# A change to a kernel

A Trainium2 kernel in raw Bass. Each change is traced through the code before it is run; then its result is given, and at the end why.

## The inputs

From the reference program:

~~~python
D_MODEL = 1024
BATCH = 1
SEQ = 256
DEPTH = 2
CHUNK = 64
Q_BLOCK = 128
HEAD_DIM = 64
N_HEADS_FOX = 6
N_HEADS_SB = 5
N_HEADS_DSA = 5
W_FOX = N_HEADS_FOX * HEAD_DIM
W_SB = N_HEADS_SB * HEAD_DIM
W_DSA = N_HEADS_DSA * HEAD_DIM
KV_LATENT = 128
N_IDX_HEADS = 4
IDX_DIM = 64
TOPK_MAX = 256
ROPE_THETA = 500000.0
ROPE_DIM = HEAD_DIM // 4
D_FF = 2816
N_BRANCH = 3
EPS = 1e-6
D_IN = 3 * W_FOX + N_HEADS_FOX + 3 * W_SB + W_DSA + KV_LATENT + N_IDX_HEADS * IDX_DIM + IDX_DIM + N_IDX_HEADS + N_BRANCH * D_MODEL
GRID_W = 64
CTX_LEN = 256
N_MOD = 9
NA_HEADS = 8
NA_HEAD_DIM = 64
NA_WIDTH = NA_HEADS * NA_HEAD_DIM
NA_KH = 8
NA_KW = 16
POOL_WINDOWS = (2, 4, 8, 16)
POOL_GROUPS = len(POOL_WINDOWS)
POOL_WIDTH = D_MODEL - NA_WIDTH
POOL_GROUP_DIM = POOL_WIDTH // POOL_GROUPS
EVEN_IN_WIDTH = 3 * NA_WIDTH + POOL_WIDTH
EVEN_MIX_WIDTH = NA_WIDTH + POOL_WIDTH
CONV_WIDTH = D_MODEL
CONV_K = 3
N_EVEN = (DEPTH + 1) // 2
N_ODD = DEPTH // 2
RMS_EPS = 1e-6
NEG_INF = -1e30
def setup_inputs(seed=0):
    out = dict(first_inputs(seed))
    for name, value in second_inputs(seed + 1).items():
        if name != "x":
            out[name + "_2"] = value
    return out
def setup_inputs(seed=0):
    import zlib
    import numpy as np
    out = dict(_drawn_inputs(seed))
    spreads = {}
    factors = {'g_kv_latent': 6.521,
     'g_idx_k': 2.759,
     'g_ffn2': 3.691,
     'mod_b_2': 3.161,
     'norm_g_2': 3.961,
     'na_rpb_2': 8.0,
     'final_g_2': 2.828}
    for name, (base, spread) in spreads.items():
        noise = np.random.default_rng([zlib.crc32(name.encode()), seed]).standard_normal(out[name].shape)
        drawn = base * np.exp(spread * noise) if base else spread * noise
        out[name] = jnp.asarray(drawn.astype(out[name].dtype))
    for name, factor in factors.items():
        out[name] = (out[name] * factor).astype(out[name].dtype)
    return out
~~~

## The kernel

This version passes the check below. Parts that the changes do not touch are left out, as marked.

~~~python
from contextlib import ExitStack
import concourse.bass as bass
import numpy as np
from concourse import mybir
ALU = mybir.AluOpType
ACT = mybir.ActivationFunctionType
F32 = mybir.dt.float32
F32R = mybir.dt.float32r
AX_X = mybir.AxisListType.X
P = 128
SEQ = 256
NB = SEQ // P
D = 1024
DC = D // P
# ... lines 15 to 17 left out
DEPTH = 2
EPS = 1e-6
HD = 64
HF, HS, HX = 6, 5, 5
# ... lines 22 to 24 left out
NEG = -1e30
UNIT = 2048
RING = 3
QA, KA, VA, FA = 0, 384, 768, 1152
QB, KB, VB = 1158, 1478, 1798
QC, CKV, QI, KI, WI, GATES = 2118, 2438, 2566, 2822, 2886, 2890
NPJ = GATES
# ... lines 32 to 40 stand in the diff
def constants():
    i = np.arange(P)
    parts = []
    def add(name, a):
        a = np.asarray(a, np.float32)
        full = np.zeros((P, a.shape[1]), np.float32)
        full[:a.shape[0]] = a
        at = sum(p.shape[1] for p in parts)
        CONSTS[name] = (at, a.shape[1])
        parts.append(full)
# ... lines 51 to 64 left out
    add("window", np.tile(np.where(ok, 0.0, NEG), (2, 1)))
# ... lines 66 to 83 left out
def program(nc, t, out):
    with ExitStack() as ctx:
        made = {}
        def sem(name):
            if name not in made:
                made[name] = ctx.enter_context(nc.semaphore(name))
            return made[name]
        def sb(name, shape, dt=F32):
            return ctx.enter_context(nc.sbuf_tensor(name, shape, dt))
        ps = ctx.enter_context(nc.psum_tensor("ps", [P, 8, 512], F32))
        raw = sb("raw", [P, RING, UNIT])
        whi = sb("whi", [P, RING, UNIT], F32R)
        wlo = sb("wlo", [P, RING, UNIT], F32R)
        X = sb("X", [P, NB, D])
        C = sb("C", [P, NB, D])
        HThi = sb("HThi", [P, DC + 1, SEQ], F32R)
# ... lines 100 to 108 left out
        work = sb("work", [P, 4096])
        modc = sb("modc", [P, DEPTH, NMOD * DC, 2])
        CT = sb("CT", [P, DC, 32])
        mrow = C[:, 0, 0:512]
        def cc(name, rows=P):
            at, n = CONSTS[name]
            return cst[0:rows, at:at + n]
        ident, ones = cc("ident"), cc("ones").broadcast_to([P, P])
# ... lines 117 to 120 left out
        PJ = arena[:, W0:W0 + 2 * NPJ].rearrange("p (b n) -> p b n", b=NB)
        GT = arena[:, W0 + 2 * NPJ:].rearrange("p (b n) -> p b n", b=NB)
        TT = arena[:, 0:20 * 256].rearrange("p (c t) -> p c t", c=20)
# ... lines 124 to 127 left out
        pool_units = []
        whole_units = set()
# ... lines 130 to 137 left out
        def phase(kind, **kw):
            phases.append(dict(kind=kind, **kw))
        x_writes = [0, 0]
        def ffn(w_gu, w_down, x, rstd=None, gate=None):
# ... lines 142 to 150 left out
        def wide_group(w, n0, n, evac):
            us = []
            for k0 in (0, 4):
                u = add_unit((kn(w, k0, 4, n0, n), 0, 4, n, P))
                us.append((u, [(k0 + c, P, c * n) for c in range(4)]))
            return us, n, evac
        rst = small[:, 464:492]
        scrap = small[:, 492:493]
        eps = small[:, 493:494]
        unit_rms = [work[:, 3584 + b * P:3584 + (b + 1) * P] for b in range(NB)]
# ... lines 161 to 195 stand in the diff
                               for at, n in ((QA, HF * HD), (QB, HS * HD), (QC, HX * HD)) for c in range(0, n, P)])
            gs = []
            for n0 in (0, 512):
                for r, (name, rows) in enumerate((("w_up_fox", HF * HD), ("w_up_sb", HS * HD), ("w_up_dsa", HX * HD))):
                    w = t[name][l]
                    full = rows // P
                    parts = [(kn(w, 0, full, n0, 512), 0, full, 512, P)]
                    ks = [(3 * r + c, P, c * 512) for c in range(full)]
                    if rows % P:
                        parts.append((kn1(w, full * P, rows % P, n0, 512), full * 512, 1, 512, rows % P))
# ... lines 206 to 211 left out
            rstd = norm(X, vcols("g_ffn2", l * DC))
# ... lines 213 to 218 left out
        for l in range(DEPTH):
# ... lines 220 to 225 left out
            if l == 0:
                w = t["even_w_in_2"][0]
                phase("dense", after_norm=True,
                      groups=[wide_group(w, n0, 512, ("copy", [PJ[:, b, n0:n0 + 512] for b in range(NB)]))
                              for n0 in range(0, 2048, 512)])
                norm(C, mcols(l, 4, 1), mcols(l, 3, 1))
                phase("dense", after_norm=True,
                      groups=[wide_group(w, n0, 512, ("copy", [GT[:, b, n0 - 512:n0] for b in range(NB)]))
# ... lines 234 to 242 stand in the diff
                phase("beside_end")
                phase("turn", src=[[work[:, 2048 + b * 512 + k * P:2048 + b * 512 + (k + 1) * P] for b in range(NB)]
                                   for k in range(4)])
                wo = t["even_w_out_2"][0]
            else:
                w = t["conv_w_in_2"][0]
                phase("dense", after_norm=True,
                      groups=[wide_group(w, n0, 512, ("copy", [GT[:, b, n0:n0 + 512] for b in range(NB)]))
                              for n0 in range(0, 3072, 512)])
                phase("conv")
# ... lines 253 to 265 left out
        for n, ph in enumerate(phases):
            first_unit.append(u)
            if ph["kind"] == "beside":
                steps = ph["steps"]
# ... lines 270 to 279 left out
        def open_phase(e, eng, n):
            if n and not phases[n]["kind"] in ("norm", "ffn", "final") and not phases[n].get("after_norm"):
                for o in ("pe", "act", "dve"):
                    if o != e:
                        eng.wait_ge(sem(f"phases_{o}"), n)
        def taker(eng):
            seen = {}
            def take(name, n=1):
                seen[name] = seen.get(name, 0) + n
# ... lines 289 to 295 stand in the diff
                    if (m // 2) % 2 == odd:
                        take("heads_turned", behind)
# ... lines 298 to 304 stand in the diff
            return copy_turned
        def linker(eng, name):
            n = [0]
            def link(i):
                n[0] += 1
                i.then_inc(sem(name), 1)
                eng.wait_ge(sem(name), n[0])
            return link
        def regions(u):
            return [(P, 0, UNIT)] if units[u] is None else [(rows, at, at + c * n) for _, at, c, n, rows in units[u]]
# ... lines 315 to 331 left out
        def wait_lo(eng, u, lead=0):
            eng.wait_ge(s_lo, lead * RING + (nsplit(u) + 1))
            if u in pool_units:
                eng.wait_ge(s_lo_pool, pool_units.index(u) + 1)
# ... lines 336 to 344 left out
        class Splitter:
            def __init__(self, eng, fn):
                self.eng, self.fn, self.at = eng, fn, 0
            def upto(self, n):
                while self.at < min(n, NU):
                    self.fn(self.eng, self.at)
                    self.at += 1
        class Beside:
            def __init__(self, step):
                self.step, self.steps, self.at, self.pace = step, [], 0, {}
            def begin(self, steps, pace):
                self.steps, self.at, self.pace = steps, 0, pace
# ... lines 357 to 363 stand in the diff
                    self.step(st)
                self.at = min(self.at + n, len(self.steps))
        def written(eng, ph, b):
            if ph["writes"]:
                eng.wait_ge(sem("c_written" if ph["x"] is C else "x_written"), ph["writes"] - NB + b + 1)
            elif ph["x"] is C:
# ... lines 370 to 383 left out
        fl = small[:, 400:412].rearrange("p (b h) -> p b h", b=NB)
        fl2 = small[:, 412:424].rearrange("p (b h) -> p b h", b=NB)
        bfr = small[:, 424:430]
        g_latent, g_index, w_kv = work[:, 2304:2304 + P], work[:, 2432:2432 + HD], work[:, 2560:2560 + P]
        csum = small[:, 436:448].rearrange("p (b h) -> p b h", b=NB)
        score_add = work[:, 3584:4096].rearrange("p (b k) -> p b k", b=NB)
        csT = work[0:HF, 3328:3584]
# ... lines 391 to 418 left out
        def near_items():
            items = []
            for h in range(NA_H):
                for b in range(NB):
                    items.append(dict(q=TT[rows_of(h), h // 2, b * P:(b + 1) * P],
                                      k=[(TT[rows_of(h), 4 + h // 2, :], 0, SEQ), (TT[rows_of(h), 8 + h // 2, :], SEQ, SEQ)],
                                      adds=[(cc("flip8"), near_bias[2 * h + b], 0, SEQ), (ident, cc("window").unsqueeze(1).broadcast_to([P, 4, 64]), 0, SEQ)],
                                      n=2 * SEQ,
                                      v=[PJ[:, c, 1024 + HD * h:1024 + HD * (h + 1)] for c in range(NB)]
# ... lines 428 to 438 stand in the diff
            out.append([dup[:, 1, b, :] for b in range(NB)])
            return out
        def near_chunks():
            out = [[PJ[:, b, c:c + P] for b in range(NB)] for c in range(0, 1024, P)]
            return out + [[GT[:, b, c:c + P] for b in range(NB)] for c in range(0, 512, P)]
        SBW = SEQ + P
        sb_abs = work[:, 0:SBW]
        sb_L = [work[:, SBW * (1 + j):SBW * (2 + j)] for j in range(2)]
        sb_l1 = [work[:, SBW * (3 + j):SBW * (4 + j)] for j in range(2)]
        sb_ls = [work[:, SBW * (5 + j):SBW * (6 + j)] for j in range(2)]
# ... lines 449 to 458 left out
        def _(sp):
            sp.dma_start(cst[:], t["consts"]).then_inc(sem("consts_in"), 16)
            sp.dma_start(X[:], t["x"][0].rearrange("(b p) d -> p b d", p=P)).then_inc(sem("x_in"), 16)
            for src, chunk, row in t["vectors"]:
                sp.dma_start(work[row:row + src.shape[0], chunk * P:(chunk + 1) * P], src).then_inc(sem("vectors_in"), 16)
# ... lines 464 to 468 left out
            def load(u):
                free(u)
                for src, at, c, n, rows in units[u]:
# ... lines 472 to 474 left out
                    sp.dma_start(dst, src).then_inc(s_raw[u % RING], 16)
            def load_gu(ph, u, h, g0, lead=0):
                free(u, lead)
                src = ph["gu"].rearrange("(c p) (s n) -> p c s n", p=P, s=2)
                dst = raw[:, u % RING, :].rearrange("p (c s n) -> p c s n", c=4, s=2)
                for s in range(2):
                    sp.dma_start(dst[:, :, s, :], src[:, 4 * h:4 * h + 4, s, bass.ds(g0, GW)]).then_inc(s_raw[u % RING], 16)
# ... lines 482 to 486 left out
            for ph in phases:
# ... lines 488 to 503 left out
                elif ph["kind"] == "beside":
                    for _, us, j, _ in ph["steps"]:
                        load(us[j][0])
            sp.wait_ge(sem("out_written"), 16 * NB)
        @block.gpsimd
        def _(pool):
            def bcast(src):
                return src.partition_broadcast(P)
            def through(n):
                for o in ("pe", "act", "dve"):
                    pool.wait_ge(sem(f"phases_{o}"), n)
            for n, ph in enumerate(phases):
# ... lines 516 to 522 stand in the diff
                        nc.gpsimd.tensor_tensor(wlo[at], raw[at], whi[at].bitcast(F32), ALU.subtract).then_inc(s_lo_pool, 1)
                elif ph["kind"] == "prepare":
                    l = ph["l"]
                    through(n - 3)
                    pool.dma_start(bfr, bcast(t["b_forget"][l])).then_inc(sem("prep_in"), 16)
                    pool.dma_start(g_latent, bcast(t["g_kv_latent"][l])).then_inc(sem("prep_in"), 16)
                    pool.dma_start(g_index, bcast(t["g_idx_k"][l])).then_inc(sem("prep_in"), 16)
                    pool.dma_start(w_kv, t["w_kv_up"][l]).then_inc(sem("prep_in"), 16)
# ... lines 531 to 535 left out
                elif ph["kind"] == "near_turn":
                    through(n - 3)
                    rpb = t["na_rpb_2"]
                    for m in range(16):
                        h, b = m // 2, m % 2
                        for r in range(2):
                            rq = 2 * b + r
                            at = (h * 15 + 7 - rq) * 31 + 15 - 63
                            src = bass.AP(rpb.tensor, at, [[1, 64], [31, 4], [1, 64]])
                            pool.dma_start(near_bias[m][64 * r:64 * r + 64, :].rearrange("p (k c) -> p k c", k=4),
                                           src).then_inc(sem("near_in"), 16)
                    through(n - 1)
                    pool.dma_start(poolA.rearrange("p g s t -> p (g s t)"), t["pool_mats"]).then_inc(sem("pool_in"), 16)
                    pool.dma_start(poolW, t["pool_w_2"][0].rearrange("g p f -> p g f")).then_inc(sem("pool_in"), 16)
        @block.tensor
        def _(pe):
            take = taker(pe)
            def mm(o, lhsT, rhs, first=True, last=True):
                return nc.tensor.matmul(o, lhsT, rhs, start=first, stop=last)
            def three(o, lh, ll, wh, wl, first, last):
# ... lines 556 to 562 stand in the diff
                        take(freed[(m // 2) % 2])
                    for b, src in enumerate(blocks):
                        w = src.shape[-1]
                        i = nc.tensor.transpose(ps[0:w, bank, (m % 2) * SEQ + b * P:(m % 2) * SEQ + (b + 1) * P], src, ident)
                    if m % 2 or m == len(chunks) - 1:
                        i.then_inc(sem(done), 1)
                pairs = (len(chunks) + 1) // 2
                for m in range(max(0, pairs - 4), pairs):
                    take(freed[m % 2])
# ... lines 572 to 586 left out
            def beside_step(st):
                _, us, j, ev = st
# ... lines 589 to 593 left out
                last_mod[:] = [1] if ev[0] == "mod" else []
                if ev[0] == "mod":
                    pe.wait_ge(s_raw[r], 16 * raw_count(u))
                else:
                    wait_lo(pe, u)
                for m, (kc, rows, at) in enumerate(ks):
                    first, last = kc == 0, kc == DC - 1
                    if ev[0] == "mod":
# ... lines 602 to 610 stand in the diff
                    (row if ev[0] == "mod" else owed).append(1)
            last_mod = []
            beside = Beside(beside_step)
            def run_items(items, places=()):
                N = len(items)
                for n in range(N + 2):
                    if n < N:
# ... lines 618 to 648 left out
            def dense(ph, nx, nb):
                gs = ph["groups"]
                waits = gs[0][2][0] not in ("add", "addgate")
# ... lines 652 to 654 left out
                for g, (us, w, ev) in enumerate(gs):
# ... lines 656 to 658 left out
                    def part(u, ks, blocks):
                        wait_lo(pe, u)
                        r = u % RING
                        for kc, rows, at in ks:
                            first = u == us[0][0] and kc == ks[0][0]
# ... lines 664 to 693 left out
            def norm_turn(ph, b):
# ... lines 695 to 699 left out
                for half in range(2):
                    for k in range(4):
                        o = ps[:, 4 + 2 * b + half, k * P:(k + 1) * P]
                        src = ph["x"][:, b, (4 * half + k) * P:(4 * half + k + 1) * P]
# ... lines 704 to 787 left out
            for n, ph in enumerate(phases):
# ... lines 789 to 797 left out
                elif kind == "turn":
                    turn(ph["src"], "turned", ("turned_read", "turned_read"))
                elif kind == "ffn":
                    ffn(ph, follows(n), nb)
                elif kind == "dense":
                    dense(ph, follows(n), nb)
                elif kind == "beside":
                    beside.begin(ph["steps"], ph["pace"])
                elif kind == "beside_end":
                    beside.go()
# ... lines 808 to 830 stand in the diff
                        for h in range(HI):
                            i = mm(ps[:, 2 * b + h % 2, (h // 2) * SEQ:(h // 2) * SEQ + n_k],
                                   TT[rows_of(h), 16 + h // 2, b * P:(b + 1) * P], TT[rows_of(h), 18, 0:n_k])
                        i.then_inc(sem("index_dots"), 1)
                        beside.index(0, 1, 2, 3)
                elif kind == "softmax":
                    run_items(softmax_items(), [2 * HF])
                elif kind == "near_turn":
                    turn(near_chunks(), "heads_turned", ("heads_read_dve", "heads_read_act"))
                    pe.wait_ge(sem("pool_in"), 32)
                    for n_g in range(5):
# ... lines 842 to 846 left out
                        if n_g >= 1:
# ... lines 848 to 851 left out
                            mm(ps[:, 6 + g % 2, 0:SEQ], poolW[:, g, :], work[:, (g % 2) * SEQ:(g % 2 + 1) * SEQ]).then_inc(sem("pool_mapped"), 1)
# ... lines 853 to 856 left out
                elif kind == "stick":
                    def z(h):
# ... lines 859 to 861 left out
                        mm(Z[:, SEQ:SBW], k[:, P:SEQ], q[:, P:SEQ]).then_inc(sem("stick_z"), 1)
                    def acc(h):
                        take("stick_l1")
                        A, l1 = ps[:, 2 + h % 2, :], sb_l1[h % 2]
# ... lines 866 to 868 left out
                        mm(A[:, SEQ:SBW], cc("after"), l1[:, SEQ:SBW]).then_inc(sem("stick_acc"), 1)
                    def pv(h):
# ... lines 871 to 874 left out
                        mm(ps[:, 5, HD * h:HD * (h + 1)], a[:, SEQ:SBW], v[1], False, True).then_inc(sem("stick_pv"), 1)
# ... lines 876 to 898 left out
        def _(act):
            take = taker(act)
            link = linker(act, "act_chain")
            split = Splitter(act, split_hi)
            A = nc.scalar.activation
            copy_turned = turned_copier(act, take, lambda o, x: A(o, x, ACT.Copy), "heads_read_act")
            def hi_of_turned(dst, done, wait):
                for m in range(0, len(dst), 2):
# ... lines 907 to 910 left out
                    i.then_inc(sem(done), 1)
            def turn_dst(src, tile):
                return [(blocks[0].shape[-1], tile[0:blocks[0].shape[-1], m, :]) for m, blocks in enumerate(src)]
            def exps(items):
                for n, it in enumerate(items):
# ... lines 916 to 918 left out
                    A(prob[n % 2][:, 0:it["n"]], ps[:, n % 2, 0:it["n"]], ACT.Exp, bias=nmx[:, n:n + 1], scale=SCALE,
                      accum_out=rsum[:, n:n + 1]).then_inc(sem("item_exp"), 1)
                    beside.item(n)
                for n in (len(items), len(items) + 1):
                    beside.item(n)
                take("item_turned", min(2, len(items)))
            summed = []
            def gates():
# ... lines 927 to 941 stand in the diff
                written(act, ph, b)
                link(A(work[:, b * D:(b + 1) * D], ph["x"][:, b, :], ACT.Square, accum_out=ssq[:, b:b + 1]))
            def root(b):
                A(ssq2[:, b:b + 1], ssq[:, b:b + 1], ACT.Sqrt, scale=1.0 / D, bias=eps).then_inc(sem("root"), 1)
            def norm_block(ph, b):
                if ph["shift"] is not None:
                    square(ph, b)
                    root(b)
                for half in range(2):
# ... lines 951 to 958 left out
                    A(HThi[:, 4 * half:4 * half + 4, b * P:(b + 1) * P],
                      hf[:, 4 * half:4 * half + 4, b * P:(b + 1) * P], ACT.Copy).then_inc(sem("h_hi"), 1)
            def gate_copy(ph, half, bank, coef):
                take("gate_turned")
                A(gateB[:, half * 512:(half + 1) * 512], ps[:, bank, :], ACT.Copy, scale=coef).then_inc(sem("gate_read"), 1)
            for n, ph in enumerate(phases):
# ... lines 965 to 992 left out
                elif kind == "ffn":
                    split.upto(first_unit[n] + RING)
                    u0, n0 = ph["u0"], ph["f"] * GROUPS
                    def silu(lead):
                        act.wait_ge(s_used, lead * RING + (u0 + 2) if isinstance(lead, int) and lead == 0
                                    else lead * RING + (u0 + 1))
                        for b in range(NB):
                            scale = 1.0 if ph["rstd"] is None else ph["rstd"][:, b:b + 1]
                            A(sg[:, b, :], ps[:, b, 0:GW], ACT.Silu, scale=scale).then_inc(sem("ffn_silu"), 1)
                    def act_hi(lead, own=0):
                        act.wait_ge(sem("ffn_turned"), lead + (n0 + 1))
                        A(AT[own][0][:], ps[:, 2, :].rearrange("p (c t) -> p c t", c=2), ACT.Copy).then_inc(sem("ffn_act_hi"), 1)
# ... lines 1005 to 1028 left out
                elif kind == "dense":
# ... lines 1030 to 1035 left out
                    for g, (us, w, ev) in enumerate(ph["groups"]):
                        last = us[-1][0]
                        split.upto(last + (RING - 1 if follows(n) and g == len(ph["groups"]) - 1 else RING))
                        if ev[0] == "copy":
                            act.wait_ge(s_used, last + 1)
                            for b in range(NB):
                                scale = 1.0 if ph.get("rstd") is None else ph["rstd"][:, b:b + 1]
                                i = A(ev[1][b], ps[:, 2 * (g % 2) + b, 0:w], ACT.Copy, scale=scale)
                            i.then_inc(sem("group_read"), 1)
                    if follows(n):
                        norm_block(follows(n), 0)
                elif kind == "beside":
                    beside.begin(ph["steps"], ph["pace"])
                elif kind == "beside_end":
                    beside.go()
# ... lines 1051 to 1059 stand in the diff
                        A(work[:, at:at + P], PJ[:, b, CKV:CKV + P], ACT.Square, accum_out=ssq[:, b:b + 1])
                        i = A(work[:, at + P:at + P + HD], PJ[:, b, KI:KI + HD], ACT.Square, accum_out=ssq[:, 2 + b:3 + b])
# ... lines 1062 to 1072 stand in the diff
                    exps(near_items())
                elif kind == "near_turn":
                    copy_turned(near_chunks(), 1)
                    for g in range(4):
                        take("pool_scaled")
                        A(HThi[:, 4 + g, :], pool_out[g % 2], ACT.Copy).then_inc(sem("pool_hi"), 1)
                elif kind == "index":
# ... lines 1080 to 1087 left out
                elif kind == "stick":
# ... lines 1089 to 1094 left out
                    def weight(h):
# ... lines 1096 to 1098 left out
                        A(sb_a[h % 2], sb_a[h % 2], ACT.Exp).then_inc(sem("stick_exp"), 1)
# ... lines 1100 to 1109 left out
                elif kind == "conv":
                    for k in range(DC + 1):
                        if k < DC:
                            take("conv_turned")
                            link(A(conv_in[k % 2][:, 1:1 + SEQ], ps[:, k % 4, 0:SEQ], ACT.Copy))
                            A(conv_y[k % 2], conv_in[k % 2][:, 0:SEQ], ACT.Copy, scale=vcol("conv_w", k)).then_inc(sem("conv_tap"), 1)
                        if k:
                            take("conv_value")
                            A(HThi[:, k - 1, :], conv_out[(k - 1) % 2], ACT.Copy).then_inc(sem("conv_hi"), 1)
                close_phase("act", act)
        @block.vector
        def _(dve):
            take = taker(dve)
            link = linker(dve, "dve_chain")
            split = Splitter(dve, split_lo)
            V = nc.vector
            def lo_of_turned(src):
                for m in range(0, len(src), 2):
                    bank = (m // 2) % 4
                    take("turned_hi")
                    for j, blocks in enumerate(src[m:m + 2]):
                        rows = blocks[0].shape[-1]
# ... lines 1132 to 1134 left out
            copy_turned = turned_copier(dve, take, V.tensor_copy, "heads_read_dve")
            pv_seen = [0]
            def run_items(items, ys):
# ... lines 1138 to 1150 left out
                for n in range(N + 2):
                    if n < N:
                        take("item_scores")
                        link(V.reduce_max(mx[:, n:n + 1], ps[:, n % 2, 0:items[n]["n"]], AX_X))
                        V.tensor_scalar(nmx[:, n:n + 1], mx[:, n:n + 1], -SCALE, None, ALU.mult).then_inc(sem("item_max"), 1)
# ... lines 1156 to 1188 left out
            def add_bias():
                if pending:
                    _, l, k0 = pending.pop()
                    take("row_turned")
                    r = VEC_ROWS["mod_b"] + l * NMOD * DC + k0
                    rows = ps[:, 7, :].rearrange("p (k m r) -> p k r m", k=4, m=4)
                    link(V.tensor_reduce(four, rows[:, :, 0:2, :], AX_X, ALU.add))
                    V.tensor_tensor(modc[:, l, k0:k0 + 4, :], four,
                                    vec[:, r:r + 4].unsqueeze(2).broadcast_to([P, 4, 2]), ALU.add).then_inc(sem("beside_read"), 1)
            def beside_step(st):
                _, us, j, ev = st
# ... lines 1200 to 1206 left out
            beside = Beside(beside_step)
# ... lines 1208 to 1210 left out
            def norm_scale(ph, b):
                if ph["shift"] is not None:
                    rstd = rst[:, 2 * ph["k"]:2 * ph["k"] + 2]
                    link(inverse_root(rstd, b))
                    V.tensor_scalar(unit_rms[b], ident, rstd[:, b:b + 1], None, ALU.mult).then_inc(sem("rms_ready"), 1)
            def norm_parts(ph, b):
                if ph["shift"] is None:
                    for half in range(2):
                        take("h_turned")
                        V.tensor_tensor(hf[:, 4 * half:4 * half + 4, b * P:(b + 1) * P],
                                        ps[:, 4 + 2 * b + half, :].rearrange("p (k t) -> p k t", k=4),
                                        ph["gain"][:, 4 * half:4 * half + 4].unsqueeze(2).broadcast_to([P, 4, P]),
                                        ALU.mult).then_inc(sem("h_gained"), 1)
# ... lines 1224 to 1229 left out
                for half in range(2):
                    take("h_hi")
                    at = (slice(None), slice(4 * half, 4 * half + 4), slice(b * P, (b + 1) * P))
                    V.tensor_tensor(HTlo[at], hf[at], HThi[at].bitcast(F32), ALU.subtract).then_inc(sem("h_ready"), 1)
# ... lines 1234 to 1238 left out
            for n, ph in enumerate(phases):
# ... lines 1240 to 1242 left out
                if kind == "norm":
# ... lines 1244 to 1247 left out
                    if ph["shift"] is None:
                        rstd = rst[:, 2 * ph["k"]:2 * ph["k"] + 2]
# ... lines 1250 to 1252 left out
                        V.tensor_copy(rstd[:], rstd[:]).then_inc(sem("rstd_ready"), 1)
# ... lines 1254 to 1264 left out
                elif kind == "ffn":
# ... lines 1266 to 1280 left out
                                i = V.scalar_tensor_tensor(out=av[:, b, :], in0=ps[:, b, GW:2 * GW], scalar=ph["rstd"][:, b:b + 1],
                                                           in1=sg[:, b, :], op0=ALU.mult, op1=ALU.mult)
                        i.then_inc(sem("ffn_act"), 1)
                    def act_lo(lead, own=0):
                        dve.wait_ge(sem("ffn_act_hi"), lead + (n0 + 1))
                        V.tensor_tensor(AT[own][1][:], ps[:, 2, :].rearrange("p (c t) -> p c t", c=2), AT[own][0][:].bitcast(F32),
                                        ALU.subtract).then_inc(sem("ffn_act_lo"), 1)
# ... lines 1288 to 1302 left out
                    for b in range(NB):
# ... lines 1304 to 1308 left out
                        if ph["gate"]:
                            link(V.tensor_tensor(xn[:, b, :], y, gateB, ALU.mult))
                            V.tensor_tensor(x[:, b, :], x[:, b, :], xn[:, b, :], ALU.add).then_inc(sem(name), 1)
                        else:
                            V.scalar_tensor_tensor(out=x[:, b, :], in0=y, scalar=0.5, in1=x[:, b, :],
                                                   op0=ALU.mult, op1=ALU.add).then_inc(sem(name), 1)
# ... lines 1315 to 1321 left out
                elif kind == "dense":
# ... lines 1323 to 1325 left out
                    for g, (us, w, ev) in enumerate(ph["groups"]):
# ... lines 1327 to 1332 left out
                        if ev[0] == "merge":
                            _, r, n0 = ev
# ... lines 1335 to 1345 left out
                        elif ev[0] in ("add", "addgate"):
                            n0 = ev[1]
                            final = g == len(ph["groups"]) - 1
                            for b in range(NB):
# ... lines 1350 to 1354 left out
                                if ev[0] == "add":
                                    i = V.tensor_tensor(o, p, o, ALU.add)
                                else:
                                    gated = work[:, (P2 + b) * 512:(P2 + b + 1) * 512]
                                    link(V.tensor_tensor(gated, p, gateB[:, n0:n0 + 512], ALU.mult))
                                    i = V.tensor_tensor(o, o, gated, ALU.add)
                                if final:
                                    i.then_inc(sem("x_written"), 1)
                                    if follows(n):
# ... lines 1364 to 1371 stand in the diff
                        V.scalar_tensor_tensor(out=PJ[:, b, CKV:CKV + P], in0=PJ[:, b, CKV:CKV + P], scalar=ssq2[:, b:b + 1],
                                               in1=g_latent, op0=ALU.mult, op1=ALU.mult)
                        link(V.scalar_tensor_tensor(out=PJ[:, b, KI:KI + HD], in0=PJ[:, b, KI:KI + HD],
# ... lines 1375 to 1400 stand in the diff
                    for b in range(NB):
                        w = (b + 1) * P
                        take("index_relu")
                        for h in range(HI):
                            at = 1024 + b * 1024 + (h % 2) * 512 + (h // 2) * SEQ
                            r = work[:, at:at + w]
                            link(V.scalar_tensor_tensor(out=sc[:, 0:w], in0=r, scalar=PJ[:, b, WI + h:WI + h + 1],
                                                        in1=cc(f"chunks{b}") if h == 0 else sc[:, 0:w], op0=ALU.mult, op1=ALU.add))
                        left = work[:, 512:512 + w]
                        for r8 in range(TOPK // 8):
                            src = sc[:, 0:w] if r8 == 0 else left
# ... lines 1412 to 1419 left out
                elif kind == "near_turn":
                    copy_turned(near_chunks(), 0)
                    for n_g in range(6):
                        if n_g < 4:
                            g = n_g
                            take("pooled")
                            V.tensor_copy(work[:, (g % 2) * SEQ:(g % 2 + 1) * SEQ], ps[:, 4 + g % 2, 0:SEQ]).then_inc(sem("pooled_copied"), 1)
                        if 1 <= n_g < 5:
                            g = n_g - 1
                            take("pool_mapped")
                            V.tensor_scalar(pool_out[g % 2], ps[:, 6 + g % 2, 0:SEQ], vcol("pool_scale", g), None,
                                            ALU.mult).then_inc(sem("pool_scaled"), 1)
                        if n_g >= 2:
                            g = n_g - 2
                            take("pool_hi")
                            V.tensor_tensor(HTlo[:, 4 + g, :], pool_out[g % 2], HThi[:, 4 + g, :].bitcast(F32),
                                            ALU.subtract).then_inc(sem("pool_split"), 1)
                elif kind == "near":
                    run_items(near_items(), [([work[:, 2048 + b * 512:2048 + (b + 1) * 512] for b in range(NB)], 4, 0, NA_H)])
                elif kind == "stick":
                    before = cc("before")
                    def logs(h):
# ... lines 1442 to 1447 left out
                        V.tensor_tensor(l1[:, SEQ:SBW], l1[:, SEQ:SBW], before, ALU.mult).then_inc(sem("stick_l1"), 1)
                    def weight(h):
# ... lines 1450 to 1453 left out
                        V.tensor_tensor(a, ps[:, 2 + h % 2, 0:SBW], sb_ls[h % 2], ALU.add).then_inc(sem("stick_arg"), 1)
                        take("stick_exp")
                        V.tensor_tensor(a[:, 0:P], a[:, 0:P], before, ALU.mult)
                        V.tensor_tensor(a[:, SEQ:SBW], a[:, SEQ:SBW], before, ALU.mult).then_inc(sem("stick_a"), 1)
# ... lines 1458 to 1467 left out
                elif kind == "conv":
# ... lines 1469 to 1471 left out
                    for h in range(2):
                        c = 1024 + h * 512
                        V.tensor_tensor(GT[:, :, c:c + 512], GT[:, :, c:c + 512], GT[:, :, c + 1024:c + 1536],
                                        ALU.mult).then_inc(sem("conv_z"), 1)
                    for k in range(DC + 1):
                        if k < DC:
# ... lines 1478 to 1482 left out
                            V.tensor_tensor(conv_out[k % 2], ps[:, k % 4, SEQ:2 * SEQ], y, ALU.mult).then_inc(sem("conv_value"), 1)
                        if k:
                            take("conv_hi")
                            V.tensor_tensor(HTlo[:, k - 1, :], conv_out[(k - 1) % 2], HThi[:, k - 1, :].bitcast(F32),
                                            ALU.subtract).then_inc(sem("conv_split"), 1)
# ... lines 1488 to 1506 left out
        at, n = 0, ap.shape[0]
# ... lines 1508 to 1532 left out
~~~

## The check

Each version is built for the chip and then run in the instruction-level simulator with its race detector on. The run must end, and the outputs must be finite and agree with the reference within bounds. A version can fail by a data race, a semaphore race, a deadlock, NaN or inf, wrong values, a read of memory that it has not written, or a refusal by the build. The simulator fills memory that was never written with NaN and refuses most reads of bytes that still belong to an earlier tile.

## Change 1, to the kernel above

~~~diff
--- before.py
+++ after.py
@@ -32,9 +32,11 @@
 NA_H = 8
 NMOD = 9
 POOL_WORDS = 896
-BESIDE = ("GmmmGmmmmmmmmmmmmmmmGGGG", "GmGmGmmGmmGmGm", "mmmmmmmmmm")
-PACE = (dict(prepare=(2, 2), latent=2, heads=3, index=(1, 1, 1, 1), item=(1, 1), stick=1),
-        dict(prepare=(2, 2), latent=2, heads=3, index=(0, 1, 0, 1), item=(1, 0), stick=1),
+PJ_FIRST = ((CKV, NPJ), (1926, CKV))
+PJ_LATER = ((1414, 1926), (902, 1414), (390, 902), (0, 390))
+BESIDE = ("JmJJmJmGmmmmGmmmmmGGGG", "JmJJmJmGmmmmGmmmmmGGGG", "mmmmmmmmmm")
+PACE = (dict(prepare=2, latent=2, heads=2, index=(1, 1, 1, 1), rest=(2, 2), item=(1, 1, 1, 1, 1, 0), stick=1),
+        dict(prepare=2, latent=2, heads=2, index=(1, 1, 1, 1), rest=(2, 2), item=(1, 1, 1, 1, 1, 0), stick=1),
         dict(item=(1, 1)))
 SCALE = HD ** -0.5
 CONSTS = {}
@@ -161,35 +163,35 @@
         def vcols(name, k):
             r = VEC_ROWS[name] + k
             return vec[:, r:r + DC]
-        def numbered(order, **begin):
-            at = dict(dict(G=0, m=0), **begin)
-            for what in order:
-                yield at[what], what
-                at[what] += 1
+        mod_groups = iter([(l, r) for l in range(DEPTH) for r in range(NMOD * D // 512)])
+        def mod_group():
+            l, r = next(mod_groups)
+            group = wide_group(t["mod_w_2"][l], r * 512, 512, ("mod", l, r * 512 // P))
+            whole_units.update(u for u, _ in group[0])
+            return group
         for l in range(DEPTH):
             rstd = norm(X, vcols("g_ffn1", l * DC))
             ffn(t["w_ffn1_gu"][l], t["w_ffn1_down"][l], X, rstd)
             rstd = norm(X, vcols("g_mix", l * DC))
             w = t["w_in"][l]
-            gs = []
-            for n0 in range(0, NPJ, 512):
-                n = min(512, NPJ - n0)
-                gs.append(wide_group(w, n0, n, ("copy", [PJ[:, b, n0:n0 + n] for b in range(NB)])))
-            phase("dense", groups=gs, rstd=rstd, after_norm=True, conditions=l == 0)
-            steps = []
-            for r, what in numbered(BESIDE[l]):
+            def projected(n0, n1, *more):
+                return wide_group(w, n0, n1 - n0, ("copy", [PJ[:, b, n0:n1] for b in range(NB)], *more))
+            phase("dense", groups=[projected(*ends) for ends in PJ_FIRST], rstd=rstd, after_norm=True, conditions=l == 0)
+            steps, gates_at, later = [], iter(range(0, 3 * D, 512)), iter(PJ_LATER)
+            for what in BESIDE[l]:
                 if what == "G":
-                    us, n, ev = wide_group(w, GATES + r * 512, 512,
-                                           ("sigmoid", [GT[:, b, r * 512:(r + 1) * 512] for b in range(NB)], rstd))
+                    n0 = next(gates_at)
+                    us, n, ev = wide_group(w, GATES + n0, 512,
+                                           ("sigmoid", [GT[:, b, n0:n0 + 512] for b in range(NB)], rstd))
+                elif what == "J":
+                    us, n, ev = projected(*next(later), rstd)
                 else:
-                    us, n, ev = wide_group(t["mod_w_2"][l], r * 512, 512, ("mod", l, r * 512 // P))
-                if what == "G":
+                    us, n, ev = mod_group()
+                if what != "m" and n == 512:
                     pool_units.extend(u for u, _ in us)
-                else:
-                    whole_units.update(u for u, _ in us)
                 steps += [("unit", us, j, ev) for j in range(2)]
             phase("beside", steps=steps, pace=PACE[l])
-            for kind in ("prepare", "latent", "turn_heads", "index", "softmax", "stick"):
+            for kind in ("prepare", "latent", "turn_index", "index", "turn_rest", "softmax", "stick"):
                 phase(kind, l=l)
             phase("beside_end")
             phase("turn", src=[[PJ[:, b, at + c:at + min(c + P, n)] for b in range(NB)]
@@ -234,9 +236,8 @@
                               for n0 in (512, 1024)])
                 phase("near_turn")
                 steps = []
-                for r, what in numbered(BESIDE[2], m=BESIDE[1].count("m")):
-                    us, n, ev = wide_group(t["mod_w_2"][1], r * 512, 512, ("mod", 1, r * 512 // P))
-                    whole_units.update(u for u, _ in us)
+                for _ in BESIDE[2]:
+                    us, n, ev = mod_group()
                     steps += [("unit", us, j, ev) for j in range(2)]
                 phase("beside", steps=steps, pace=PACE[2])
                 phase("near")
@@ -289,7 +290,7 @@
                 eng.wait_ge(sem(name), seen[name])
             return take
         def turned_copier(eng, take, copy, read):
-            def copy_turned(src, odd):
+            def copy_turned(src, odd, first=0):
                 behind = 0
                 for m in range(0, len(src), 2):
                     behind += 1
@@ -298,7 +299,7 @@
                         behind = 0
                         for j, blocks in enumerate(src[m:m + 2]):
                             rows = blocks[0].shape[-1]
-                            i = copy(TT[0:rows, m + j, :], ps[0:rows, (m // 2) % 4, j * SEQ:(j + 1) * SEQ])
+                            i = copy(TT[0:rows, first + m + j, :], ps[0:rows, (m // 2) % 4, j * SEQ:(j + 1) * SEQ])
                         i.then_inc(sem(read), 1)
                 if behind:
                     take("heads_turned", behind)
@@ -357,7 +358,7 @@
             def index(self, *quarters):
                 self.go(sum(self.pace["index"][q] for q in quarters))
             def item(self, n):
-                self.go(self.pace["item"][n % 2])
+                self.go(self.pace["item"][n % len(self.pace["item"])])
             def go(self, n=None):
                 n = len(self.steps) - self.at if n is None else n
                 for st in self.steps[self.at:self.at + n]:
@@ -428,11 +429,14 @@
                                       + [GT[:, c, 512 + HD * h:512 + HD * (h + 1)] for c in range(NB)],
                                       y=ps[:, 4 + b, HD * h:HD * (h + 1)]))
             return items
-        def head_chunks():
+        def rest_chunks():
             out = []
-            for at, n in ((QA, 384), (KA, 384), (QB, 320), (KB, 320), (QC, 320)):
+            for at, n in ((QA, 384), (KA, 384), (QB, 320), (KB, 320)):
                 for c in range(0, n, P):
                     out.append([PJ[:, b, at + c:at + min(c + P, n)] for b in range(NB)])
+            return out
+        def index_chunks():
+            out = [[PJ[:, b, QC + c:QC + min(c + P, HX * HD)] for b in range(NB)] for c in range(0, HX * HD, P)]
             dup = work[:, 0:512].rearrange("p (j b n) -> p j b n", j=2, b=NB)
             out.append([dup[:, 0, b, :] for b in range(NB)])
             out += [[PJ[:, b, QI + c:QI + c + P] for b in range(NB)] for c in (0, P)]
@@ -516,7 +520,7 @@
                 if ph["kind"] == "beside_end":
                     for _, us, j, _ in ph["steps"]:
                         u = us[j][0]
-                        if u in whole_units:
+                        if u not in pool_units:
                             continue
                         pool.wait_ge(s_hi, nsplit(u) + 1)
                         at = (slice(None), u % RING, slice(UNIT - POOL_WORDS, UNIT))
@@ -556,7 +560,7 @@
                 mm(o, lh, wh, first, False)
                 mm(o, ll, wh, False, False)
                 return mm(o, lh, wl, False, last)
-            def turn(chunks, done, freed, first=0):
+            def turn(chunks, done, freed):
                 for m, blocks in enumerate(chunks):
                     bank = (m // 2) % 4
                     if m % 2 == 0 and m // 2 >= 4:
@@ -602,9 +606,10 @@
                         i = mm(ps[32 * m:32 * m + 32, 6, :], CT[:, kc, :],
                                raw[:, r, at:at + 512], j == 0, j == 1)
                     else:
-                        wh, wl = whi[:, r, at:at + 512], wlo[:, r, at:at + 512]
+                        w = ev[1][0].shape[-1]
+                        wh, wl = whi[:, r, at:at + w], wlo[:, r, at:at + w]
                         for b in range(NB):
-                            i = three(ps[:, 6 + b, :], HThi[:, kc, b * P:(b + 1) * P],
+                            i = three(ps[:, 6 + b, 0:w], HThi[:, kc, b * P:(b + 1) * P],
                                       HTlo[:, kc, b * P:(b + 1) * P], wh, wl, first, last)
                 i.then_inc(s_used, 1)
                 if j == 1:
@@ -808,23 +813,31 @@
                     turn_row()
                     settle()
                 elif kind == "prepare":
-                    beside.go(sum(beside.pace["prepare"]))
+                    beside.go(beside.pace["prepare"])
                 elif kind == "latent":
-                    mm(ps[:, 3, 0:HF], cc("upto"), fl2[:, 0, :])
-                    mm(ps[:, 3, 8:8 + HF], ones, fl2[:, 0, :], True, False)
-                    mm(ps[:, 3, 8:8 + HF], cc("upto"), fl2[:, 1, :], False, True)
                     for b in range(NB):
                         i = nc.tensor.transpose(ps[:, 0, b * P:(b + 1) * P], PJ[:, b, CKV:CKV + P], ident)
                     i.then_inc(sem("latent_turned"), 1)
                     beside.go(beside.pace["latent"])
                     take("latent_copied")
                     for b in range(NB):
-                        mm(ps[:, 1, b * P:(b + 1) * P], work[:, 512 + b * P:512 + (b + 1) * P], w_kv)
-                        i = nc.tensor.transpose(ps[0:HF, 2, b * P:(b + 1) * P], csum[:, b, :], ident)
+                        i = mm(ps[:, 1, b * P:(b + 1) * P], work[:, 512 + b * P:512 + (b + 1) * P], w_kv)
                     i.then_inc(sem("latent_up"), 1)
-                elif kind == "turn_heads":
-                    turn(head_chunks(), "heads_turned", ("heads_read_dve", "heads_read_act"))
+                elif kind == "turn_index":
+                    turn(index_chunks(), "heads_turned", ("heads_read_dve", "heads_read_act"))
                     beside.go(beside.pace["heads"])
+                elif kind == "turn_rest":
+                    turn(rest_chunks(), "heads_turned", ("heads_read_dve", "heads_read_act"))
+                    beside.go(beside.pace["rest"][0])
+                    take("forget_log")
+                    mm(ps[:, 4, 0:HF], cc("upto"), fl2[:, 0, :])
+                    mm(ps[:, 4, 8:8 + HF], ones, fl2[:, 0, :], True, False)
+                    mm(ps[:, 4, 8:8 + HF], cc("upto"), fl2[:, 1, :], False, True).then_inc(sem("forget_summed"), 1)
+                    beside.go(beside.pace["rest"][1])
+                    take("forget_copied")
+                    for b in range(NB):
+                        i = nc.tensor.transpose(ps[0:HF, 5, b * P:(b + 1) * P], csum[:, b, :], ident)
+                    i.then_inc(sem("forget_turned"), 1)
                 elif kind == "index":
                     for b in range(NB):
                         n_k = (b + 1) * P
@@ -927,15 +940,16 @@
                 if summed:
                     u, ev = summed.pop()
                     act.wait_ge(s_used, u + 1)
+                    w, f = ev[1][0].shape[-1], ACT.Sigmoid if ev[0] == "sigmoid" else ACT.Copy
                     for b in range(NB):
-                        i = A(ev[1][b], ps[:, 6 + b, :], ACT.Sigmoid, scale=ev[2][:, b:b + 1])
+                        i = A(ev[1][b], ps[:, 6 + b, 0:w], f, scale=ev[2][:, b:b + 1])
                     i.then_inc(sem("beside_read"), 1)
             def beside_step(st):
                 _, us, j, ev = st
                 u = us[j][0]
                 gates()
                 split.upto(u + RING)
-                if j == 1 and ev[0] == "sigmoid":
+                if j == 1 and ev[0] != "mod":
                     summed.append((u, ev))
             beside = Beside(beside_step)
             def square(ph, b):
@@ -1051,9 +1065,17 @@
                     gates()
                 elif kind == "latent":
                     beside.go(beside.pace["latent"])
-                elif kind == "turn_heads":
-                    copy_turned(head_chunks(), 1)
+                elif kind == "turn_index":
+                    copy_turned(index_chunks(), 1, len(rest_chunks()))
                     beside.go(beside.pace["heads"])
+                elif kind == "turn_rest":
+                    gates()
+                    take("forget_sum")
+                    link(A(fl2[:], fl[:], ACT.Abs))
+                    link(A(fl2[:], fl2[:], ACT.Exp, scale=-1.0))
+                    A(fl2[:], fl2[:], ACT.Ln, bias=1.0).then_inc(sem("forget_ln"), 1)
+                    copy_turned(rest_chunks(), 1)
+                    beside.go(sum(beside.pace["rest"]))
                 elif kind == "prepare":
                     for b in range(NB):
                         at = 512 + b * (P + HD)
@@ -1062,11 +1084,7 @@
                     link(i)
                     for at, size in ((0, P), (2, HD)):
                         A(ssq2[:, at:at + 2], ssq[:, at:at + 2], ACT.Sqrt, scale=1.0 / size, bias=eps).then_inc(sem("root"), 1)
-                    take("forget_sum")
-                    link(A(fl2[:], fl[:], ACT.Abs))
-                    link(A(fl2[:], fl2[:], ACT.Exp, scale=-1.0))
-                    A(fl2[:], fl2[:], ACT.Ln, bias=1.0).then_inc(sem("forget_ln"), 1)
-                    beside.go(sum(beside.pace["prepare"]))
+                    beside.go(beside.pace["prepare"])
                 elif kind == "softmax":
                     exps(softmax_items())
                 elif kind == "near":
@@ -1364,8 +1382,6 @@
                                         norm_first(follows(n), b)
                 elif kind == "prepare":
                     dve.wait_ge(sem("prep_in"), 64 * (ph["l"] + 1))
-                    V.tensor_tensor(fl[:], PJ[:, :, FA:FA + HF], bfr.unsqueeze(1).broadcast_to([P, NB, HF]),
-                                    ALU.add).then_inc(sem("forget_sum"), 1)
                     take("root", 2)
                     link(V.reciprocal(ssq2[:, 0:4], ssq2[:, 0:4]))
                     for b in range(NB):
@@ -1375,26 +1391,34 @@
                                                     scalar=ssq2[:, 2 + b:3 + b], in1=g_index, op0=ALU.mult, op1=ALU.mult))
                     rope([PJ[:, b, QC:QC + HX * HD].rearrange("p (h d) -> p h d", d=HD) for b in range(NB)], HX)
                     rope([PJ[:, b, QI:QI + 5 * HD].rearrange("p (h d) -> p h d", d=HD) for b in range(NB)], 5)
-                    beside.go(beside.pace["prepare"][0])
-                    take("forget_ln")
-                    V.scalar_tensor_tensor(out=fl2[:], in0=fl[:], scalar=0.0, in1=fl2[:], op0=ALU.min, op1=ALU.subtract)
-                    beside.go(beside.pace["prepare"][1])
+                    beside.go(beside.pace["prepare"])
                 elif kind == "latent":
                     take("latent_turned")
-                    V.tensor_copy(work[:, 512:512 + SEQ], ps[:, 0, 0:SEQ])
-                    V.tensor_copy(csum[:], ps[:, 3, 0:16].rearrange("p (b h) -> p b h", b=2)[:, :, 0:HF]).then_inc(sem("latent_copied"), 1)
+                    V.tensor_copy(work[:, 512:512 + SEQ], ps[:, 0, 0:SEQ]).then_inc(sem("latent_copied"), 1)
                     beside.go(beside.pace["latent"])
                     take("latent_up")
-                    V.tensor_scalar(csT, ps[0:HF, 2, 0:SEQ], -1.0 / SCALE, None, ALU.mult)
                     link(V.tensor_copy(KV, ps[:, 1, 0:SEQ].rearrange("p (b n) -> p b n", b=NB)))
                     rope([KV[:, b, 0:HD].rearrange("p (h d) -> p h d", d=HD) for b in range(NB)], 1)
                     dup = work[:, 0:512].rearrange("p (j b n) -> p j b n", j=2, b=NB)
                     for e in range(2):
                         V.tensor_copy(dup[:, 0, :, HD * e:HD * (e + 1)], KV[:, :, 0:HD])
                         V.tensor_copy(dup[:, 1, :, HD * e:HD * (e + 1)], PJ[:, :, KI:KI + HD])
-                elif kind == "turn_heads":
-                    copy_turned(head_chunks(), 0)
+                elif kind == "turn_index":
+                    copy_turned(index_chunks(), 0, len(rest_chunks()))
                     beside.go(beside.pace["heads"])
+                elif kind == "turn_rest":
+                    V.tensor_tensor(fl[:], PJ[:, :, FA:FA + HF], bfr.unsqueeze(1).broadcast_to([P, NB, HF]),
+                                    ALU.add).then_inc(sem("forget_sum"), 1)
+                    copy_turned(rest_chunks(), 0)
+                    take("forget_ln")
+                    V.scalar_tensor_tensor(out=fl2[:], in0=fl[:], scalar=0.0, in1=fl2[:],
+                                           op0=ALU.min, op1=ALU.subtract).then_inc(sem("forget_log"), 1)
+                    beside.go(beside.pace["rest"][0])
+                    take("forget_summed")
+                    V.tensor_copy(csum[:], ps[:, 4, 0:16].rearrange("p (b h) -> p b h", b=2)[:, :, 0:HF]).then_inc(sem("forget_copied"), 1)
+                    beside.go(beside.pace["rest"][1])
+                    take("forget_turned")
+                    V.tensor_scalar(csT, ps[0:HF, 5, 0:SEQ], -1.0 / SCALE, None, ALU.mult)
                 elif kind == "index":
                     sc = work[:, 0:SEQ]
                     top = small[:, 448:456]
~~~

### Trace

1. The hunks in order.
   - Constants: `PJ_FIRST`, `PJ_LATER`, and new `BESIDE` and `PACE`.
   - Phase list: `numbered` is replaced by the iterator `mod_groups`; the first dense phase has two groups; J units join the beside work; phases become prepare, latent, turn_index, index, turn_rest.
   - Near: its beside loop calls `mod_group()`.
   - `copy_turned` gains `first`, and `item` indexes modulo the pace length.
   - Chunk lists are split into `rest_chunks` and `index_chunks`.
   - Pool: units outside `pool_units` are skipped.
   - PE: `turn` loses `first`; beside matmuls use width `w` in banks 6 and 7; forget sums move to bank 4 and their transposes to bank 5.
   - ACT: J evacuation uses Copy; the forget log moves to turn_rest.
   - DVE: `fl`, `fl2`, `csum` and `csT` move to turn_rest.

2. Column cover of PJ. First come 2438..2890 (452 wide) and 1926..2438 (512). Later come 1414..1926, 902..1414 and 390..902 (512 each), and 0..390 (390). The union is 0..2890 with no hole. Each width is at most 512 fp32, one PSUM bank. A 390-wide unit occupies 4*390 = 1560 words of 2048.

3. Are the early readers served by the first two groups? Prepare reads CKV 2438, KI 2822 and QC 2118; rope reads QI 2566 over 5*64, ending at 2886; index reads WI 2886..2890. All lie at or above 1926, so the dense phase has written them.

4. Are the four J groups done before turn_rest? Each letter is two steps. The last J is letter index 5, steps 10 and 11. Steps issued before turn_rest are prepare 2, latent 2, heads 2, and index 4 for each of two blocks, 14 in all. Step 12 on ACT calls `gates()`, which pops the last J. Its Copy into PJ is issued in the index phase, before the phase's close, and `open_phase` makes the others wait on `phases_act`. The forget input at 1152 comes from the second J. Ordered.

5. J unit plumbing. `projected(*next(later), rstd)` gives `ev = ("copy", dsts, rstd)`, so `ev[2][:, b:b+1]` is the scale. ACT.Copy with a [P,1] scale from PSUM to SBUF is a legal form. The 390-wide unit is outside `pool_units`; Pool skips it by `if u not in pool_units: continue`, and `wait_lo` then needs only `s_lo`. The split functions are left out. The DVE beside step is also left out.

6. Turning. `index_chunks` has 3 QC, dup0, 2 QI and dup1, 7 in all. With `first = 12` they land in TT 12..18; QI is at 16 and 17, dup1 at 18, which matches `TT[..., 16 + h // 2]` and `TT[..., 18]`. That is 4 pairs: both readers take two, and PE takes four at the end. `rest_chunks` has 12 chunks, 6 pairs: PE takes at m = 8 and 10, then four more, six in all; the readers increment three each. Counts balance.

7. Forget chain. DVE writes `fl` and increments `forget_sum`. ACT takes it, makes Abs, Exp, Ln with links, and increments `forget_ln`. DVE takes that after its copies and increments `forget_log`. PE, after its turn and two steps, takes it, sums into bank 4 and increments `forget_summed`. DVE copies `csum`, `forget_copied`; PE transposes into bank 5, `forget_turned`; DVE writes `csT`. Could the order of waits form a cycle? ACT waits only on `forget_sum`, which DVE issues first. DVE's waits are on PE increments whose own waits DVE has already met. None is visible.

8. Memory of the moved chain. Index writes work up to 1024+1024+512+256+256 = 3072, and `score_add` at 3584..4096; `csT` is 3328..3584. `bfr`, `fl` and `csum` lie in small 400..448, and `top` begins at 448. No overlap. Banks 4 and 5 are outside turn banks 0..3 and beside banks 6 and 7.

9. Banks 6 and 7 are shared by mod rows and J or G. The `settle` and owed waits are partly left out; J takes the same path as G there, with `beside_read` incremented by the same line.

10. Modulation groups. `mod_groups` yields DEPTH * NMOD * D // 512 = 2 * 18 = 36 pairs. How many calls draw from it? `JmJJmJmGmmmmGmmmmmGGGG` splits as JmJJmJm (3 m), Gmmmm (4), Gmmmmm (5), GGGG (0): 12 m, 4 J, 6 G. J and G match four `PJ_LATER` entries and six gate blocks. Both layers use that string, giving 24.

11. The near string is `mmmmmmmmmm`, 10 m. Against the old code: BESIDE[1] held 8 m and near numbering started at 8, so 8 + 10 = 18 filled layer 1, with BESIDE[0] filling 18 for layer 0. The old total was 36. The new total is 12 + 12 + 10 = 34.

12. Which are lost? First layer: (0, 0..11). Second: (0, 12..17) and (1, 0..5). Near: (1, 6..15). Pairs (1,16) and (1,17) are never drawn. They would write modc[:, 1, 64:72], through `V.tensor_tensor(modc[:, l, k0:k0 + 4, :], ...)` with k0 = 64 and 68. `mod_group` is a new name, so no left-out unchanged line can call it.

13. Does anything read those columns? Nine modulations of eight chunks: index 8 is the last of layer 1. The old code computed it, and the second network's ffn takes a gate, copied by `gate_copy` into `gateB` and multiplied in `V.tensor_tensor(xn[:, b, :], y, gateB, ALU.mult)`. The exact `ffn` call is left out, but triples of shift, scale and gate (the mixer's norm uses 4 and 3) put the last ffn gate at 8. `modc` is a fresh `sb` tensor with no printed fill, so the read meets unwritten bytes, which hold NaN, and it would enter X before the final norm.

14. Weighing. Ordering, banks and coverage of the moved forget chain close. The shortfall of two groups is the same on every schedule. The forecast is that layer 1's last gate is read from `modc` without having been written, showing itself as NaN thereafter. The remaining doubt is the left-out handling of `conditions` with only two dense groups, and the unprinted gate call.

Verdict before the run: it reads memory that it has not written, or goes out of bounds (chance of passing: 36 in 100).

### Result

The version read memory that it had not written, or went out of bounds.

~~~text
RuntimeError: Attempt to read data for sbuf tensor modc (id: 22) accessed memory that's uninitialized
~~~

## Trying a fix

Steps 10 to 13 found it: 12 + 12 + 10 draws against 36 groups leave the last gate of layer 1 in `modc` unwritten, the tensor the message names. A repair needs two more draws; adding them to `BESIDE[2]` leaves all earlier phases untouched.

~~~diff
--- before.py
+++ after.py
@@ -35,5 +35,5 @@
 PJ_FIRST = ((CKV, NPJ), (1926, CKV))
 PJ_LATER = ((1414, 1926), (902, 1414), (390, 902), (0, 390))
-BESIDE = ("JmJJmJmGmmmmGmmmmmGGGG", "JmJJmJmGmmmmGmmmmmGGGG", "mmmmmmmmmm")
+BESIDE = ("JmJJmJmGmmmmGmmmmmGGGG", "JmJJmJmGmmmmGmmmmmGGGG", "mmmmmmmmmmmm")
 PACE = (dict(prepare=2, latent=2, heads=2, index=(1, 1, 1, 1), rest=(2, 2), item=(1, 1, 1, 1, 1, 0), stick=1),
         dict(prepare=2, latent=2, heads=2, index=(1, 1, 1, 1), rest=(2, 2), item=(1, 1, 1, 1, 1, 0), stick=1),
~~~

With 12 + 12 + 12 draws all 36 groups are computed, and (1,16) and (1,17) fill columns 64 to 71 before layer 1 of the second network reads them. Near now has 24 steps; its items pace 18, so `beside_end` runs six instead of two. Every engine walks the same list, and units still load through the ring. The remaining risks are left-out code tied to the step count and wrong values that the stop hid. Chance of passing: 88 in 100.

The patched version passed the check.

The patched version passed, which confirms that two more draws close the gap; it was not run on a chip. The patch cures the fault and gives up nothing of the change. It defers more near work to `beside_end`. "leave the last gate of layer 1" rests on a left-out `ffn` call: the printed arithmetic gives `modc[:, 1, 64:72]`, not its reader. Adding one `m` to each layer string would also supply the two draws.

## Why change 1 failed

The deciding rule comes from the code. All modulation groups come from one iterator over `DEPTH` times `NMOD * D // 512`, and only a drawn group is loaded, multiplied and stored in `modc`. Nothing compares the letters `m` in `BESIDE` with the length of that iterator.

Before the change, 18, 8 and 10 `m`, with the near numbering starting at `BESIDE[1].count("m")`, covered both layers.

A chip would meet the fault too: by the code the two groups are never computed, so it would use whatever the SBUF held. Not run.

The trace in hindsight. The forecast was right about the unwritten read of `modc`. Steps 10 to 12 decided it, and their counts hold when recounted.

Step 7 is false in "ACT waits only on `forget_sum`": in `turn_rest` ACT also takes `heads_turned` in `copy_turned`, and `gates()` waits on `s_used` whenever a group is pending. Its next sentence, that DVE's waits are on PE increments whose own waits DVE has already met, is false too: DVE takes `forget_ln`, which ACT increments, and PE's `turn` also waits on `heads_read_act`. Step 14's "showing itself as NaN thereafter" is false, and so is step 13's expectation that the NaN would enter X: the run stopped at the read itself.

Step 13's gate at index 8 rested on a left-out call and a guess; the message confirms an unwritten `modc` read, not which instruction. Steps 4, 5 and 9 leaned on left-out lines: ACT's part of the index phase, and the split, beside and settle lines. The patched version leaves those parts alone and passes, so the simulator found no fault in them, nor in `conditions` with two dense groups.

To carry over. When work items move from numbered ranges to one shared iterator consumed by schedule strings, count the letters in every string and compare the sum with the iterator's length. Then find who reads the outputs of any item left over.
